# A change to a kernel

A Trainium2 kernel in Tile for eight cores. Each change is traced through the code before it is run; then its result is given, and at the end why.

## The inputs

From the reference program:

~~~python
D_MODEL = 1024
BATCH = 1
SEQ = 1024
DEPTH = 1
GRID_W = 64
CTX_LEN = 256
HEAD_DIM = 64
NA_HEADS = 8
NA_WIDTH = NA_HEADS * HEAD_DIM
NA_WIN_H = 8
NA_WIN_W = 16
HY_WIDTH = D_MODEL // 2
HY_ORDER = 2
HY_SHORT = 3
HY_EMB = 33
HY_BANDS = (HY_EMB - 1) // 2
HY_FFN = 64
HY_FAST_DECAY = 0.3
HY_SLOW_DECAY = 1.5
HY_TARGET = 1e-2
HY_FILTER_SCALE = 0.008
HY_PROJ = (HY_ORDER + 1) * HY_WIDTH
FFN_HIDDEN = -(-(8 * D_MODEL) // (3 * 256)) * 256
N_MOD = 6
ROPE_THETA = 10000.0
RMS_EPS = 1e-6
NEG_INF = -1e30
IN_SPLITS = (NA_WIDTH, 2 * NA_WIDTH, 3 * NA_WIDTH, 3 * NA_WIDTH + HY_WIDTH,
             3 * NA_WIDTH + 2 * HY_WIDTH, 3 * NA_WIDTH + HY_PROJ, 3 * NA_WIDTH + HY_PROJ + D_MODEL)
IN_WIDTH = 3 * NA_WIDTH + HY_PROJ + 2 * D_MODEL
kernel_name = 'hybrid_na_hyena_dit_block'
_drawn_inputs = setup_float32
def setup_float32(seed: int = 0) -> dict:
    key = jax.random.key(0)
    ks = jax.random.split(key, 32)
    f32 = jnp.float32
    def nrm(k, shape, scale):
        return jax.random.normal(k, shape, f32) * scale
    return {
        'x': nrm(ks[0], (BATCH, SEQ, D_MODEL), 1.0),
        'c': nrm(ks[1], (BATCH, D_MODEL), 1.0),
        'ctx': nrm(ks[2], (BATCH, CTX_LEN, D_MODEL), 1.0),
        'c_ctx': nrm(ks[3], (D_MODEL,), 1.0),
        'w_ada': nrm(ks[4], (DEPTH, D_MODEL, N_MOD * D_MODEL), D_MODEL ** -0.5),
        'b_ada': nrm(ks[5], (DEPTH, N_MOD * D_MODEL), 0.02),
        'norm1_g': 1.0 + nrm(ks[6], (DEPTH, D_MODEL), 0.02),
        'norm2_g': 1.0 + nrm(ks[7], (DEPTH, D_MODEL), 0.02),
        'w_in': nrm(ks[8], (DEPTH, D_MODEL, IN_WIDTH), D_MODEL ** -0.5),
        'na_rpb': nrm(ks[9], (DEPTH, NA_HEADS, 2 * NA_WIN_H - 1, 2 * NA_WIN_W - 1), 0.1),
        'hy_conv_w': nrm(ks[10], (DEPTH, HY_SHORT, HY_PROJ), HY_SHORT ** -0.5),
        'hy_conv_b': nrm(ks[11], (DEPTH, HY_PROJ), 0.02),
        'hy_ffn_w1': nrm(ks[12], (DEPTH, HY_EMB, HY_FFN), HY_EMB ** -0.5),
        'hy_ffn_b1': nrm(ks[13], (DEPTH, HY_FFN), 0.1),
        'hy_ffn_w2': nrm(ks[14], (DEPTH, HY_FFN, HY_FFN), HY_FFN ** -0.5),
        'hy_ffn_b2': nrm(ks[15], (DEPTH, HY_FFN), 0.1),
        'hy_sin_freq': 1.0 + nrm(ks[16], (DEPTH, HY_FFN), 0.05),
        'hy_ffn_w3': nrm(ks[17], (DEPTH, HY_FFN, 2 * HY_ORDER * HY_WIDTH), HY_FILTER_SCALE),
        'hy_bias': nrm(ks[18], (DEPTH, HY_ORDER, HY_WIDTH), 0.2),
        'w_na_o': nrm(ks[19], (DEPTH, NA_WIDTH, D_MODEL), NA_WIDTH ** -0.5),
        'w_hy_o': nrm(ks[20], (DEPTH, HY_WIDTH, D_MODEL), HY_WIDTH ** -0.5),
        'w_out': nrm(ks[21], (DEPTH, D_MODEL, D_MODEL), D_MODEL ** -0.5),
        'ffn_w1': nrm(ks[22], (DEPTH, D_MODEL, FFN_HIDDEN), D_MODEL ** -0.5),
        'ffn_w3': nrm(ks[23], (DEPTH, D_MODEL, FFN_HIDDEN), D_MODEL ** -0.5),
        'ffn_w2': nrm(ks[24], (DEPTH, FFN_HIDDEN, D_MODEL), FFN_HIDDEN ** -0.5),
        'final_g': 1.0 + nrm(ks[25], (D_MODEL,), 0.02),
    }
def setup_float32(seed=0):
    import zlib
    import numpy as np
    out = dict(_drawn_inputs(seed))
    spreads = {}
    factors = {'norm1_g': 3.081, 'norm2_g': 6.051, 'na_rpb': 8.0, 'final_g': 2.835}
    for name, (base, spread) in spreads.items():
        noise = np.random.default_rng([zlib.crc32(name.encode()), seed]).standard_normal(out[name].shape)
        drawn = base * np.exp(spread * noise) if base else spread * noise
        out[name] = __import__('jax').numpy.asarray(drawn.astype(out[name].dtype))
    for name, factor in factors.items():
        out[name] = (out[name] * factor).astype(out[name].dtype)
    return out
def setup_inputs():
    return {k: jnp.asarray(v).astype(jnp.bfloat16) for k, v in setup_float32(0).items()}
~~~

## The kernel

This version passes the check below.

~~~python
import math
import numpy as np
import ml_dtypes
import concourse.bass as bass
from concourse.libnrt import PhysicalAddress, get_dma_mask_from_physical, logical_to_physical_core_id
from concourse import mybir
F32 = mybir.dt.float32
BF = mybir.dt.bfloat16
ACT = mybir.ActivationFunctionType
ALU = mybir.AluOpType
AX = mybir.AxisListType
NEG = -1e30
NRING = 15
NR2 = 4
GROUPS = [list(range(8))]
COLWIN = (0, 8, 24, 32)
def input_shard_spec():
    return {
        "na_rpb": (None, ("core_a", "core_b", "hbm"), None, None),
        "hy_bias": (None, None, ("core_a", "core_b", "hbm")),
        "w_ada": (None, None, ("core_a", "core_b", "hbm")),
        "b_ada": (None, ("core_a", "core_b", "hbm")),
    }
def _bf(a):
    return np.ascontiguousarray(np.asarray(a, np.float32)).astype(ml_dtypes.bfloat16)
def _constants():
    out = {}
    ident = np.eye(128, dtype=np.float32)
    selqI = np.zeros((128, 64), np.float32)
    selqP = np.zeros((128, 64), np.float32)
    selkI = np.zeros((128, 64), np.float32)
    selkP = np.zeros((128, 64), np.float32)
    for d in range(64):
        selqI[d, d] = 0.125
        selkI[64 + d, d] = 1.0
        if d % 32 < 16:
            s, v = d + 16, -1.0
        else:
            s, v = d - 16, 1.0
        selqP[s, d] = 0.125 * v
        selkP[64 + s, d] = v
    out["sel"] = _bf(np.concatenate([ident, selqI, selqP, selkI, selkP], 1))
    t = np.arange(1024)
    inv = 10000.0 ** (-np.arange(16, dtype=np.float64) / 16)
    rows, cols = t // 64, t % 64
    ang = np.zeros((64, 1024))
    for d in range(64):
        pos = rows if d < 32 else cols
        ang[d] = pos * inv[d % 16]
    cs = np.concatenate([np.cos(ang), np.sin(ang)], 1)
    out["rope"] = np.concatenate([cs, cs], 0).astype(np.float32)
    augq = np.zeros((16, 1024), np.float32)
    order = t.reshape(2, 8, 4, 16)[:, ::-1].transpose(0, 2, 1, 3).reshape(-1)
    augq[rows[order], t] = 1.0
    start = np.clip(np.arange(16) - 4, 0, 8)
    augk = np.full((16, 1024), NEG, np.float32)
    for r in range(16):
        augk[r, (rows >= start[r]) & (rows < start[r] + 8)] = 0.0
    out["aug"] = _bf(np.concatenate([augq, augk], 1))
    out["neg"] = _bf(np.full((64, 736), NEG, np.float32))
    L = 1024
    tl = np.linspace(0.0, 1.0, L)
    w = 2.0 * math.pi * np.arange(L) / L
    bands = np.linspace(1e-4, 15, 16)
    z = np.concatenate([tl[:, None], np.cos(bands * w[:, None]), np.sin(-bands * w[:, None])], 1)
    zf = z.T.astype(np.float32)
    zh = zf.astype(ml_dtypes.bfloat16).astype(np.float32)
    out["z"] = _bf(np.concatenate([zh, zf - zh], 0))
    mn, mx = math.log(1e-2) / 1.5, math.log(1e-2) / 0.3
    deltas = np.abs(np.linspace(mn, mx, 512))
    decay = np.exp(-tl[:, None] * deltas) / 1024.0
    p = np.arange(128)[:, None]
    tile = np.arange(8)[None, :]
    tt = 256 * (tile % 4) + 2 * p + tile // 4
    out["decay"] = np.ascontiguousarray(decay[tt].reshape(128, 8, 8, 64).transpose(2, 0, 1, 3)).reshape(8, 128, 512).astype(np.float32)
    s = np.arange(512)
    f = np.arange(512)
    we = np.pi / 2048 * np.outer(2 * s, 2 * f + 1)
    wo = np.pi / 2048 * np.outer(2 * s + 1, 2 * f + 1)
    def blk(m):
        return m.reshape(4, 128, 512).transpose(1, 0, 2)
    ff = np.stack([blk(np.cos(we)), blk(np.sin(we)), blk(np.cos(wo)), blk(np.sin(wo))], 1)
    out["ff"] = _bf(ff.reshape(128, 4 * 4 * 512))
    fi = np.stack([blk(np.cos(we).T), blk(np.sin(we).T)], 1)
    out["fi"] = _bf(fi.reshape(128, 2 * 4 * 512))
    return out
def kernel(tc, ins, outs):
    nc = tc.nc
    out = outs[0]
    C = {k: nc.inline_tensor(v, name="cst_" + k) for k, v in _constants().items()}
    pid = nc.sync.partition_id()
    from contextlib import ExitStack
    W = {k: ins[k] for k in ins}
    w_in = W["w_in"][0].rearrange("(k p) n -> p k n", p=128)
    w_ada = W["w_ada"][0].rearrange("(k p) n -> p k n", p=128)
    es = ExitStack()
    s1p = ExitStack()
    per = es.enter_context(tc.sbuf_pool(name="per", bufs=1))
    wt = es.enter_context(tc.sbuf_pool(name="wt", bufs=NRING))
    ps1 = s1p.enter_context(tc.sbuf_pool(name="ps1", bufs=1))
    def wslot(shape, name, dt=BF):
        return wt.tile(shape, dt, name=name, tag="w")
    dr = es.enter_context(tc.tile_pool(name="dr", bufs=1, space=bass.MemoryType.DRAM))
    def P(shape, dt, name, pool=per, **k):
        return pool.tile(shape, dt, name=name, **k)
    s1 = ExitStack()
    sL0 = ExitStack()
    sA = sL0.enter_context(tc.sbuf_pool(name="sE", bufs=1))
    def dup(ap, n):
        return bass.AP(ap.tensor, ap.offset, [[0, n]] + [list(a) for a in ap.ap])
    ET = mybir.EngineType
    ms_ctx = ExitStack()
    ms_ctx.enter_context(tc.manual_schedule(engines={ET.PE, ET.Activation, ET.DVE, ET.Pool, ET.SP}))
    crow = P([16, 128], BF, "crow", ps1)
    nc.scalar.dma_start(out=crow[0:8, :], in_=W["c"][0].rearrange("(k p) -> k p", p=128))
    nc.scalar.dma_start(out=crow[8:16, :], in_=W["c_ctx"].rearrange("(k p) -> k p", p=128))
    xhs = [wslot([128, 4, 1024], "xh") for _ in range(2)]
    xt = [xhs[i // 4][:, i % 4] for i in range(8)]
    xd = W["x"][0].rearrange("(t p) d -> p t d", p=128)
    def load_x(h):
        nc.sync.dma_start(out=xhs[h // 2][:, 2 * (h % 2):2 * (h % 2) + 2], in_=xd[:, 2 * h:2 * h + 2])
    sel = P([128, 384], BF, "sel")
    nc.sync.dma_start(out=sel[:], in_=C["sel"][:, :])
    load_x(0)
    zt = P([66, 1024], BF, "zt", sA)
    nc.sync.dma_start(out=zt[:], in_=C["z"][:, :])
    load_x(1)
    wads = []
    for h in range(2):
        wads.append(wslot([128, 4, 768], "wad"))
        nc.sync.dma_start(out=wads[h][:], in_=w_ada[:, 4 * h:4 * h + 4, :])
    ident = sel[:, 0:128]
    selqI, selqP = sel[:, 128:192], sel[:, 192:256]
    selkI, selkP = sel[:, 256:320], sel[:, 320:384]
    wqk = wslot([128, 8, 6, 64], "wqk")
    wv = w_in[:, :, 0:3072].rearrange("p k (s n) -> p k s n", s=6)
    for sl in range(6):
        nc.sync.dma_start(out=wqk[:, :, sl, :], in_=wv[:, :, sl, bass.ds(pid * 64, 64)])
    frow = P([3, 128], BF, "frow", ps1)
    for i, nm in enumerate(("hy_sin_freq", "hy_ffn_b1", "hy_ffn_b2")):
        nc.gpsimd.dma_start(out=frow[i:i + 1, :].rearrange("a (g c) -> a g c", g=2), in_=W[nm][0:1, :].unsqueeze(1).to_broadcast([1, 2, 64]))
    w1b = P([66, 64], BF, "w1b", sA)
    nc.gpsimd.dma_start(out=w1b[:], in_=dup(W["hy_ffn_w1"][0], 2))
    w2b = P([128, 64], BF, "w2b", sA)
    nc.gpsimd.dma_start(out=w2b[:], in_=dup(W["hy_ffn_w2"][0], 2))
    bad = P([12, 128], BF, "bad", ps1)
    nc.gpsimd.dma_start(out=bad[:], in_=dup(W["b_ada"][0].rearrange("(b p) -> b p", p=128), 2))
    rows = P([24, 128], BF, "rows", ps1)
    for i, nm in enumerate(("norm1_g", "norm2_g")):
        nc.gpsimd.dma_start(out=rows[8 * i:8 * i + 8, :], in_=W[nm][0].rearrange("(k p) -> k p", p=128))
    nc.gpsimd.dma_start(out=rows[16:24, :], in_=W["final_g"].rearrange("(k p) -> k p", p=128))
    t1d = dr.tile([64, 736], BF, name="t1d")
    nc.gpsimd.dma_start(out=t1d[:], in_=C["neg"][:, :])
    hyb = P([1, 128], BF, "hyb", sA)
    nc.gpsimd.dma_start(out=hyb[:], in_=W["hy_bias"].rearrange("a b c -> a (b c)"))
    mh = P([128, 1], F32, "mh")
    nc.vector.memset(mh[:], -0.5)
    psS = s1.enter_context(tc.psum_pool(name="psS", bufs=2))
    psT = s1.enter_context(tc.psum_pool(name="psT", bufs=2))
    psM = s1.enter_context(tc.psum_pool(name="psM", bufs=2))
    alt = [0]
    def M(shape=(128, 512), dt=F32, name="M"):
        return psM.tile(list(shape), dt, name=name, tag="M")
    def T(shape=(128, 512), dt=F32, name="T"):
        return psT.tile(list(shape), dt, name=name, tag="T")
    def E(shape=(128, 512), dt=F32):
        alt[0] ^= 1
        return M(shape, dt) if alt[0] else T(shape, dt)
    warm = psS.tile([128, 1024], F32, name="warm", tag="S")
    def keep_warm(n):
        for i in range(n):
            nc.tensor.matmul(warm[:, 0:384], ident, sel[:], start=True, stop=True)
    junkA = P([128, 1024], BF, "junkA", sA)
    def stat(x_):
        ss = sA.tile([128, 1], F32, name="ss", tag="ss", bufs=12)
        nc.scalar.activation(junkA[:], x_, ACT.Square, accum_out=ss[:])
        ms = sA.tile([128, 1], F32, name="ms", tag="ms", bufs=12)
        nc.gpsimd.tensor_scalar(ms[:], ss[:], 1.0 / 1024, 1e-6, ALU.mult, ALU.add)
        rs = sA.tile([128, 1], F32, name="rs", tag="rs", bufs=12)
        nc.gpsimd.tensor_tensor(out=rs[:], in0=ms[:], in1=mh[:], op=ALU.pow)
        return rs
    hTs = [wslot([128, 8, 512], "hT") for _ in range(2)]
    rss = {}
    def scale(i):
        nc.vector.tensor_scalar(xt[i], xt[i], rss[i][:], None, ALU.mult)
    def trans(i, act=False):
        pT = E([128, 8, 128], BF)
        for k in range(8):
            nc.tensor.transpose(pT[:, k, :], xt[i][:, 128 * k:128 * k + 128], ident)
        o = hTs[i // 4][:, :, 128 * (i % 4):128 * (i % 4) + 128]
        if act:
            nc.scalar.copy(o, pT[:])
        else:
            nc.vector.tensor_copy(o, pT[:])
    idf = P([128, 128], F32, "idf")
    nc.vector.tensor_copy(idf[:], ident)
    keep_warm(4)
    pc0 = T([128, 16], BF)
    nc.tensor.transpose(pc0[:, 0:16], crow[:], ident[0:16, 0:16])
    sil = P([128, 16], F32, "sil")
    nc.scalar.activation(sil[:], pc0[:, 0:16], ACT.Silu)
    silq = P([128, 8, 2, 2], BF, "silq")
    sv = sil[:].rearrange("p (v k) -> p k v", v=2)
    nc.vector.tensor_copy(silq[:, :, 0, :], sv)
    nc.vector.tensor_tensor(out=silq[:, :, 1, :], in0=sv, in1=silq[:, :, 0, :], op=ALU.subtract)
    for i in range(4):
        rss[i] = stat(xt[i])
    pt = T([128, 28], BF)
    vec = P([128, 36], F32, "vec")
    fgc = vec[:, 28:36]
    nc.tensor.transpose(pt[:, 0:3], frow[:], ident[0:3, 0:3])
    nc.vector.tensor_copy(vec[:, 25:28], pt[:, 0:3])
    frq = P([128, 3], F32, "frq", sA)
    nc.vector.tensor_scalar(frq[:, 0:1], vec[:, 25:26], 1.0 / (2 * math.pi), None, ALU.mult)
    for i in range(2):
        nc.vector.tensor_tensor(out=frq[:, 1 + i:2 + i], in0=frq[:, 0:1], in1=vec[:, 26 + i:27 + i], op=ALU.mult)
    scale(0)
    scale(1)
    trans(0)
    p1 = psS.tile([128, 1024], F32, name="p1", tag="S")
    for g in range(2):
        nc.tensor.matmul(p1[64 * g:64 * g + 64, 0:512], w1b[:], zt[:, 512 * g:512 * g + 512], start=True, stop=True)
    MAGIC = 12582912.0
    SC = 6.283185
    def sin_layer(ps, i, name):
        u = P([128, 512], F32, "su", sA)
        nc.vector.tensor_scalar(u[:], ps[:, 0:512], frq[:, 0:1], frq[:, 1 + i:2 + i], ALU.mult, ALU.add)
        r = P([128, 512], F32, "sr", sA)
        nc.vector.tensor_scalar(r[:], u[:], MAGIC, MAGIC, ALU.add, ALU.subtract)
        nc.vector.tensor_tensor(out=u[:], in0=u[:], in1=r[:], op=ALU.subtract)
        h = P([128, 512], BF, name, sA)
        nc.scalar.activation(h[:], u[:], ACT.Sin, scale=SC)
        return h
    scale(2)
    trans(1)
    scale(3)
    trans(2)
    trans(3)
    pm = T([128, 6, 4])
    for b in range(6):
        for k in range(8):
            nc.tensor.matmul(pm[:, b, :], wads[k // 4][:, k % 4, 128 * b:128 * b + 128], silq[:, k].rearrange("p h v -> p (h v)"), start=(k == 0), stop=(k == 7))
    mlo = P([128, 6, 2], F32, "mlo")
    nc.vector.tensor_copy(mlo[:], pm[:, :, 2:4])
    mcol = P([128, 2, 6], F32, "mcol")
    nc.vector.tensor_tensor(out=mcol[:].rearrange("p v b -> p b v"), in0=pm[:, :, 0:2], in1=mlo[:], op=ALU.add)
    pmr = T([12, 128])
    nc.tensor.transpose(pmr[:, 0:128], mcol[:].rearrange("p v b -> p (v b)"), idf[:])
    mr = P([12, 128], F32, "mr", ps1)
    nc.vector.tensor_tensor(out=mr[:], in0=pmr[:, 0:128], in1=bad[:], op=ALU.add)
    for i in (0, 2):
        nc.vector.tensor_copy(xhs[1][0:12, i, 0:1], mr[:, 0:1])
    hid1 = sin_layer(p1, 0, "hid1")
    keep_warm(5)
    mg = P([12, 8, 128], F32, "mg", ps1)
    with tc.collective(replica_groups=GROUPS, shared_outs=[mg[:]], sems=1) as cc:
        inc = cc.remote_dma_broadcast_einops(mg[:], mr[:], remote_sem=cc.sems[0], repeat="R p f -> S p R f")
        cc.wait_inc(cc.sems[0], inc, acquire=[mg[:]])
    load_x(2)
    load_x(3)
    cwr = P([9, 128], BF, "cwr", ps1)
    cw9 = W["hy_conv_w"][0].rearrange("j (g n) -> (j g) n", g=3)
    for g in range(2):
        nc.sync.dma_start(out=cwr[:, 64 * g:64 * g + 64], in_=cw9[:, bass.ds(pid * 64, 64)])
    rope = wslot([128, 2048], "rope", F32)
    nc.sync.dma_start(out=rope[:], in_=C["rope"][:, :])
    call = wslot([128, 2, 1024], "call")
    nc.sync.dma_start(out=call[:], in_=W["ctx"][0].rearrange("(t p) d -> p t d", p=128))
    ctxt = [call[:, t2] for t2 in range(2)]
    xo = P([128, 1024], BF, "xo")
    nc.sync.dma_start(out=xo[:], in_=W["x"][0][bass.ds(pid * 128, 128), :])
    decay = P([128, 8, 64], F32, "decay", sA)
    nc.sync.dma_start(out=decay[:].rearrange("p a c -> p (a c)"), in_=C["decay"][:, :, :][bass.ds(pid, 1)][0])
    w3b = P([128, 4, 64], BF, "w3b", sA)
    w3d = W["hy_ffn_w3"][0].rearrange("h (a c) -> h a c", a=4)
    for g in range(2):
        nc.sync.dma_start(out=w3b[64 * g:64 * g + 64], in_=w3d[:, :, bass.ds(pid * 64, 64)])
    ffs = []
    for g in range(2):
        t_ = wslot([128, 2, 4, 512], "ff")
        nc.sync.dma_start(out=t_[:], in_=C["ff"][:, 4096 * g:4096 * g + 4096].rearrange("p (a b n) -> p a b n", a=2, b=4))
        ffs.append(t_)
    ff = [ffs[0][:, 0], ffs[0][:, 1], ffs[1][:, 0], ffs[1][:, 1]]
    cbb = P([128, 192], BF, "cbb", ps1)
    cbv = W["hy_conv_b"][0:1, :].rearrange("a (g n) -> a g n", g=3)
    nc.sync.dma_start(out=cbb[:].rearrange("p (g c) -> p g c", g=3), in_=cbv[0][:, bass.ds(pid * 64, 64)].partition_broadcast(128))
    q_aug = P([80, 1024], BF, "q_aug", ps1)
    k_aug = P([80, 1024], BF, "k_aug", ps1)
    nc.sync.dma_start(out=q_aug[64:80, :], in_=C["aug"][:, 0:1024])
    nc.sync.dma_start(out=k_aug[64:80, :], in_=C["aug"][:, 1024:2048])
    pt2 = M([128, 24], BF)
    nc.tensor.transpose(pt2[:, 0:24], rows[:], ident[0:24, 0:24])
    nc.vector.tensor_copy(vec[:, 0:16], pt2[:, 0:16])
    nc.vector.tensor_copy(fgc, pt2[:, 16:24])
    pmc = T([128, 8, 12])
    for r in range(8):
        nc.tensor.transpose(pmc[:, r, :], mg[:, r, :], idf[0:12, 0:12])
    modc = P([128, 2, 48], F32, "modc")
    nc.vector.tensor_copy(modc[:].rearrange("p v (i b) -> p i v b", b=6), pmc[:].rearrange("p i (v b) -> p i v b", v=2))
    g1v = vec[:, 0:8]
    aS = P([128, 2, 8], F32, "aS")
    for v in range(2):
        nc.vector.scalar_tensor_tensor(aS[:, v, :], modc[:, v, 8:16], 1.0, g1v, ALU.add, ALU.mult)
    shb = P([128, 2, 8, 2], BF, "shb")
    nc.vector.tensor_copy(shb[:, :, :, 0], modc[:, :, 0:8])
    nc.vector.tensor_tensor(out=shb[:, :, :, 1], in0=modc[:, :, 0:8], in1=shb[:, :, :, 0], op=ALU.subtract)
    wq0 = wqk[:].rearrange("p k s c -> p k (s c)")
    wqs = wslot([128, 8, 384], "wqs")
    for k in range(8):
        if k in (1, 4):
            nc.scalar.activation(wqs[:, k, :], wq0[:, k, :], ACT.Copy, scale=aS[:, 0, k:k + 1])
        else:
            nc.vector.tensor_scalar(wqs[:, k, :], wq0[:, k, :], aS[:, 0, k:k + 1], None, ALU.mult)
    keep_warm(6)
    pbi = T([128, 4, 2])
    for g in range(4):
        for k in range(8):
            wsl = wq0[:, k, 128 * g:128 * g + 128] if g < 3 else wq0[:, k, 64:192]
            nc.tensor.matmul(pbi[:, g, :], wsl, shb[:, g // 3, k, :], start=(k == 0), stop=(k == 7))
    pbc = P([128, 5], F32, "pbc")
    blo = P([128, 4], F32, "blo")
    nc.vector.tensor_copy(blo[:], pbi[:, :, 1])
    nc.vector.tensor_tensor(out=pbc[:, 0:4], in0=pbi[:, :, 0], in1=blo[:], op=ALU.add)
    nc.vector.tensor_scalar(pbc[:, 4:5], pbc[:, 0:1], 0.125, None, ALU.mult)
    a2 = P([128, 8], F32, "a2")
    nc.vector.scalar_tensor_tensor(a2[:], modc[:, 0, 32:40], 1.0, vec[:, 8:16], ALU.add, ALU.mult)
    modd = modc[:, 0, 16:48].rearrange("p (m k) -> p m k", m=4)
    wkc = P([128, 8, 128], BF, "wkc", sA)
    hcT = P([128, 8, 256], BF, "hcT", sA)
    kvc = P([128, 256], BF, "kvc", ps1)
    vc = P([128, 2, 64], BF, "vc", ps1)
    hTo = P([128, 8, 128], BF, "hTo")
    xon = P([128, 1024], BF, "xon", sA)
    kc = kvc[0:64, :]
    def ctx_a():
        for t2 in range(2):
            rss[8 + t2] = stat(ctxt[t2])
        for k in range(8):
            nc.vector.tensor_scalar(wkc[:, k, :], wq0[:, k, 64:192], aS[:, 1, k:k + 1], None, ALU.mult)
    def ctx_b():
        for t2 in range(2):
            nc.vector.tensor_scalar(ctxt[t2], ctxt[t2], rss[8 + t2][:], None, ALU.mult)
    def ctx_c():
        for t2 in range(2):
            pT = E([128, 8, 128], BF)
            for k in range(8):
                nc.tensor.transpose(pT[:, k, :], ctxt[t2][:, 128 * k:128 * k + 128], ident)
            nc.scalar.copy(hcT[:, :, 128 * t2:128 * t2 + 128], pT[:])
    def ctx_d():
        pkc = E([128, 256])
        for k in range(8):
            nc.tensor.matmul(pkc[:, 0:256], wkc[:, k, :], hcT[:, k, :], start=(k == 0), stop=(k == 7))
        nc.scalar.activation(kvc[:], pkc[:, 0:256], ACT.Identity, bias=pbc[:, 3:4])
    def ctx_e():
        pvc = E([128, 2, 64], BF)
        for t2 in range(2):
            nc.tensor.transpose(pvc[:, t2, :], kvc[64:128, 128 * t2:128 * t2 + 128], ident[64:128, 64:128])
        nc.vector.tensor_copy(vc[:], pvc[:])
    def own_a():
        rss[10] = stat(xo[:])
    def own_b():
        nc.vector.tensor_scalar(xon[:], xo[:], rss[10][:], None, ALU.mult)
    def own_c():
        pT = E([128, 8, 128], BF)
        for k in range(8):
            nc.tensor.transpose(pT[:, k, :], xon[:, 128 * k:128 * k + 128], ident)
        nc.scalar.copy(hTo[:], pT[:])
    qraw = P([64, 1024], BF, "qraw", ps1)
    qkc = P([128, 1024], BF, "qkc", ps1)
    qks = P([128, 1024], BF, "qks", ps1)
    upB = P([128, 1032], BF, "upB", ps1)
    upC = P([128, 1032], BF, "upC", ps1)
    dH = P([128, 3, 64], BF, "dH", ps1)
    dX = P([128, 3, 128], BF, "dX", ps1)
    hs = P([128, 8, 128], BF, "hs", sA)
    hm = P([128, 8, 128], BF, "hm", sA)
    for u_ in (upB, upC):
        nc.gpsimd.memset(u_[:, 0:1], 0.0)
        nc.gpsimd.memset(u_[:, 1025:1032], 0.0)
    def conv_taps():
      pt3 = E([128, 9], BF)
      nc.tensor.transpose(pt3[:, 0:9], cwr[:], ident[0:9, 0:9])
      nc.vector.tensor_copy(vec[:, 16:25], pt3[:, 0:9])
      for j in range(3):
        nc.gpsimd.tensor_scalar(dH[64:128, j, :], ident[64:128, 64:128], vec[64:128, 16 + 3 * j:17 + 3 * j], None, ALU.mult)
        for g in range(2):
            hs_ = slice(64 * g, 64 * g + 64)
            nc.gpsimd.tensor_scalar(dX[hs_, j, :], ident[hs_, :], vec[hs_, 17 + g + 3 * j:18 + g + 3 * j], None, ALU.mult)
    hd = P([128, 8, 4, 64], BF, "hd", sA)
    def taps_of(tl):
        par, b = tl // 4, tl % 4
        hf = b // 2
        lo = 256 * (b % 2)
        lhs = hid2[64 * hf:64 * hf + 64, lo:lo + 256].rearrange("h (p two) -> h p two", two=2)[:, :, par]
        ph = E([128, 256])
        nc.tensor.matmul(ph[:, 0:256], lhs, w3b[64 * hf:64 * hf + 64].rearrange("h a c -> h (a c)"), start=True, stop=True)
        nc.vector.tensor_tensor(
            out=hd[:, tl], in0=ph[:, 0:256].rearrange("p (a c) -> p a c", a=4),
            in1=decay[:, tl, :].unsqueeze(1).to_broadcast([128, 4, 64]), op=ALU.mult)
    def bias_rows():
        rp = W["na_rpb"][:, :, :, :]
        for c_lo, c_hi in ((0, 8), (8, 16), (16, 32), (32, 48), (48, 57), (57, 64)):
            n = c_hi - c_lo
            c0 = COLWIN[c_lo // 16]
            st = min(max(c_lo - 8, 0), 48)
            mid = 8 <= c_lo < 57
            src = bass.AP(rp.tensor, rp.offset + st - c_lo + 15, [[31, 15], [0 if mid else -1, n], [1, 16]])
            dst = bass.AP(t1d.tensor, c_lo * 736 + 4 * 32 + st - c0, [[32, 15], [737 if mid else 736, n], [1, 16]])
            nc.gpsimd.dma_start(out=dst, in_=src)
    def proj(n, grp):
        pp = pS[n][0 if grp < 2 else 1][:, 0 if grp else 1, :]
        for k in range(8):
            nc.tensor.matmul(pp, wqs[:, k, 128 * grp:128 * grp + 128], hTs[n][:, k, :], start=(k == 0), stop=(k == 7))
        return pp
    def ev_B(n, pp):
        nc.scalar.activation(upB[:, 1 + 512 * n:513 + 512 * n], pp, ACT.Identity, bias=pbc[:, 1:2])
    def ev_C(n, pp):
        nc.vector.tensor_scalar(upC[:, 1 + 512 * n:513 + 512 * n], pp, pbc[:, 2:3], None, ALU.add)
    def ev_q(n, pp):
        tk = slice(512 * n, 512 * n + 512)
        nc.scalar.activation(qraw[:, tk].rearrange("d (b r c) -> d r b c", b=4, r=8), pp[0:64].rearrange("d (r b c) -> d r b c", b=4, r=8)[:, ::-1], ACT.Identity, bias=pbc[0:64, 4:5], scale=0.125)
        nc.vector.scalar_tensor_tensor(qkc[:, tk], pp, pbc[:, 0:1], rope[:, 512 * n:512 * n + 512], ALU.add, ALU.mult)
        nc.vector.scalar_tensor_tensor(qks[:, tk], pp, pbc[:, 0:1], rope[:, 1024 + 512 * n:1536 + 512 * n], ALU.add, ALU.mult)
    p2 = psS.tile([128, 1024], F32, name="p2", tag="S")
    for g in range(2):
        gs = slice(64 * g, 64 * g + 64)
        nc.tensor.matmul(p2[gs, 0:512], w2b[gs, :], hid1[gs, :], start=True, stop=True)
    pS = {0: [psS.tile([128, 2, 512], F32, name="S", tag="S") for _ in range(2)]}
    for i in (4, 5, 6):
        rss[i] = stat(xt[i])
    hid2 = sin_layer(p2, 1, "hid2")
    pp = proj(0, 1)
    ev_B(0, pp)
    rss[7] = stat(xt[7])
    scale(4)
    scale(5)
    trans(4)
    trans(5)
    scale(6)
    scale(7)
    pp = proj(0, 2)
    trans(6)
    trans(7)
    ev_C(0, pp)
    pp = proj(0, 0)
    ev_q(0, pp)
    bias_rows()
    Bt = P([128, 8, 384], BF, "Bt", ps1)
    for half in range(2):
        for b in range(4):
            d0 = 4 if half == 0 else 0
            src = bass.AP(t1d.tensor, 16 * b * 736 + d0 * 32, [[32, 8], [736, 16], [1, 384]])
            nc.sync.dma_start(out=Bt[:, half * 4 + b, :], in_=src)
    fi = wslot([128, 2, 4, 512], "fi")
    nc.sync.dma_start(out=fi[:], in_=C["fi"][:, :].rearrange("p (a b n) -> p a b n", a=2, b=4))
    pS[1] = [psS.tile([128, 2, 512], F32, name="S", tag="S") for _ in range(2)]
    pp = proj(1, 1)
    ev_B(1, pp)
    ctx_a()
    for tl in (0, 1, 2):
        taps_of(tl)
    pp = proj(1, 2)
    ev_C(1, pp)
    ctx_b()
    own_a()
    conv_taps()
    ctx_c()
    for tl in (3, 4, 5):
        taps_of(tl)
    own_b()
    pp = proj(1, 0)
    for tl in (6, 7):
        taps_of(tl)
    nc.vector.memset(hd[0:1, 0, 2:4, :], 0.0)
    hybs = P([1, 128], F32, "hybs", sA)
    nc.vector.tensor_scalar(hybs[:], hyb[:], 1.0 / 1024, None, ALU.mult)
    nc.vector.tensor_tensor(out=hd[0:1, 0, 0:2, :], in0=hd[0:1, 0, 0:2, :], in1=hybs[:].rearrange("p (a c) -> p a c", a=2), op=ALU.add)
    hdv = hd[:].rearrange("p t (d a) c -> p t d (a c)", d=2)
    ev_q(1, pp)
    nc.vector.tensor_tensor(out=hs[:], in0=hdv[:, :, 0, :], in1=hdv[:, :, 1, :], op=ALU.add)
    nc.vector.tensor_tensor(out=hm[:], in0=hdv[:, :, 0, :], in1=hdv[:, :, 1, :], op=ALU.subtract)
    ctx_d()
    own_c()
    ctx_e()
    vst = P([64, 4, 512], BF, "vst", ps1)
    for cb in range(4):
        nc.gpsimd.tensor_copy(vst[0:64, cb, :].rearrange("d (r c) -> d r c", c=32), upB[0:64, 1:1025].rearrange("d (r c) -> d r c", c=64)[:, :, COLWIN[cb]:COLWIN[cb] + 32])
    ms_ctx.close()
    for k in range(8):
        nc.gpsimd.tensor_scalar(hTo[:, k, :], hTo[:, k, :], aS[:, 0, k:k + 1], modc[:, 0, k:k + 1], ALU.mult, ALU.add)
    yR = P([128, 8, 128], BF, "yR")
    nc.vector.tensor_copy(yR[:, 0, 0:1], qkc[:, 1023:1024])
    gw = []
    for g in range(4):
        t_ = wslot([128, 8, 512], "gw")
        nc.sync.dma_start(out=t_[:], in_=w_in[:, :, 3072 + 512 * g:3584 + 512 * g])
        gw.append(t_)
    wo = []
    for g in range(2):
        t_ = wslot([128, 8, 512], "wo")
        nc.sync.dma_start(out=t_[0:64], in_=W["w_na_o"][0].rearrange("(h p) n -> p h n", p=64)[:, :, 512 * g:512 * g + 512])
        nc.sync.dma_start(out=t_[64:128], in_=W["w_hy_o"][0].rearrange("(h p) n -> p h n", p=64)[:, :, 512 * g:512 * g + 512])
        wo.append(t_)
    wout = []
    for g in range(2):
        t_ = wslot([128, 8, 512], "wout")
        nc.sync.dma_start(out=t_[:], in_=W["w_out"][0].rearrange("(k p) n -> p k n", p=128)[:, :, 512 * g:512 * g + 512])
        wout.append(t_)
    for n in range(2):
        tk = slice(512 * n, 512 * n + 512)
        for dst, sI, sP in ((q_aug, selqI, selqP), (k_aug, selkI, selkP)):
            pr = T([64, 512])
            nc.tensor.matmul(pr[:], sI, qkc[:, tk], start=True, stop=False)
            nc.tensor.matmul(pr[:], sP, qks[:, tk], start=False, stop=True)
            if sI is selqI:
                nc.scalar.copy(dst[0:64, tk].rearrange("d (b r c) -> d r b c", b=4, r=8), pr[:].rearrange("d (r b c) -> d r b c", b=4, r=8)[:, ::-1])
            else:
                nc.scalar.copy(dst[0:64, tk], pr[:])
    zH = P([128, 8, 64], BF, "zH", ps1)
    zX = P([128, 8, 128], BF, "zX", ps1)
    def taps(u_, b, par, j):
        s_ = 256 * b + par + j
        return u_[:, s_:s_ + 256].rearrange("c (p two) -> c p two", two=2)[:, :, 0]
    pC = M([128, 8, 64])
    for tl in range(8):
        for j in range(3):
            nc.tensor.matmul(pC[:, tl, :], taps(upB[64:128], tl % 4, tl // 4, j), dH[64:128, j, :], start=(j == 0), stop=(j == 2))
    nc.vector.tensor_tensor(out=zH[:], in0=pC[:], in1=cbb[:, 0:64].unsqueeze(1).to_broadcast([128, 8, 64]), op=ALU.add)
    for par in range(2):
        pB = M([128, 4, 128])
        for b in range(4):
            for j in range(3):
                nc.tensor.matmul(pB[:, b, :], taps(upC, b, par, j), dX[:, j, :], start=(j == 0), stop=(j == 2))
        nc.vector.tensor_tensor(out=zX[:, 4 * par:4 * par + 4, :], in0=pB[:], in1=cbb[:, 64:192].unsqueeze(1).to_broadcast([128, 4, 128]), op=ALU.add)
    KK = P([128, 2, 2, 2, 4, 64], BF, "KK", ps1)
    for j in range(4):
        pk = E([128, 4, 128])
        for kind, src in enumerate((hs, hm, hs, hm)):
            par = kind // 2
            for b in range(4):
                nc.tensor.matmul(pk[:, kind, :], ff[kind][:, b, 128 * j:128 * j + 128], src[:, par * 4 + b, :], start=(b == 0), stop=(b == 3))
        od = sA.tile([128, 2, 128], F32, name="kod", tag="kod", bufs=2)
        nc.scalar.copy(od[:], pk[:, 2:4, :])
        for o in range(2):
            ev = pk[:, 0:2, 64 * o:64 * o + 64]
            ov = od[:, :, 64 * o:64 * o + 64]
            nc.vector.tensor_tensor(out=KK[:, o, :, 0, j, :], in0=ev, in1=ov, op=ALU.add)
            nc.vector.tensor_tensor(out=KK[:, o, :, 1, j, :], in0=ev, in1=ov, op=ALU.subtract)
    sL0.close()
    sA = s1.enter_context(tc.sbuf_pool(name="sL", bufs=1, reuse_waits="tile"))
    wq = wq0
    pv = T([128, 16, 64], BF)
    for cb in range(4):
        for rc in range(4):
            nc.tensor.transpose(pv[:, cb * 4 + rc, :], vst[0:64, cb, 128 * rc:128 * rc + 128], ident[0:64, 0:64])
    Vw = P([128, 16, 64], BF, "Vw", sA)
    nc.vector.tensor_copy(Vw[:], pv[:])
    yT = P([64, 2, 1024], BF, "yT", sA)
    sg = P([128, 16, 128], BF, "sg")
    def gate(g):
        pg = M([128, 4, 128])
        for c in range(4):
            for k in range(8):
                nc.tensor.matmul(pg[:, c, :], gw[g][:, k, 128 * c:128 * c + 128], hTo[:, k, :], start=(k == 0), stop=(k == 7))
        th = sA.tile([128, 4, 128], BF, name="th", tag="th", bufs=2)
        nc.scalar.activation(th[:], pg[:], ACT.Tanh, scale=0.5)
        nc.vector.tensor_scalar(sg[:, 4 * g:4 * g + 4, :], th[:], 0.5, 0.5, ALU.mult, ALU.add)
    def long_conv(zin, o, name):
        U = P([128, 2, 2, 4, 64], BF, "U", sA)
        fw = P([128, 4, 4, 64], BF, "fw", sA)
        for jj in range(2):
            pf = M([128, 2, 4, 64])
            for j2 in range(2):
                j = 2 * jj + j2
                for kind in range(4):
                    par = kind // 2
                    for b in range(4):
                        nc.tensor.matmul(pf[:, j2, kind, :], ff[kind][:, b, 128 * j:128 * j + 128], zin(par * 4 + b), start=(b == 0), stop=(b == 3))
            nc.scalar.copy(fw[:, :, 2 * jj:2 * jj + 2, :], pf[:].rearrange("p j k c -> p k j c"))
        gate(o)
        nc.vector.tensor_tensor(out=U[:, 0], in0=fw[:, 0:2], in1=fw[:, 2:4], op=ALU.add)
        nc.vector.tensor_tensor(out=U[:, 1], in0=fw[:, 0:2], in1=fw[:, 2:4], op=ALU.subtract)
        Uf = U[:].rearrange("p s k j c -> p s k (j c)")
        PC = P([128, 2, 2, 256], BF, "PC", sA)
        PS = P([128, 2, 2, 256], BF, "PS", sA)
        Kf = KK[:, o].rearrange("p k s j c -> p k s (j c)")
        nc.vector.tensor_tensor(out=PC[:], in0=Uf, in1=Kf[:, 0].unsqueeze(2).to_broadcast([128, 2, 2, 256]), op=ALU.mult)
        nc.vector.tensor_tensor(out=PS[:], in0=Uf, in1=Kf[:, 1].unsqueeze(2).to_broadcast([128, 2, 2, 256]), op=ALU.mult)
        Y = P([128, 2, 2, 256], BF, "Y", sA)
        nc.vector.tensor_tensor(out=Y[:, :, 0, :], in0=PC[:, :, 0, :], in1=PS[:, :, 1, :], op=ALU.subtract)
        nc.vector.tensor_tensor(out=Y[:, :, 1, :], in0=PS[:, :, 0, :], in1=PC[:, :, 1, :], op=ALU.add)
        Z = P([128, 2, 2, 4, 64], BF, "Z", sA)
        Zf = Z[:].rearrange("p s k j c -> p s k (j c)")
        nc.vector.tensor_tensor(out=Zf[:, 0], in0=Y[:, 0], in1=Y[:, 1], op=ALU.add)
        nc.vector.tensor_tensor(out=Zf[:, 1], in0=Y[:, 0], in1=Y[:, 1], op=ALU.subtract)
        py = M([128, 8, 64])
        for par in range(2):
            for b in range(4):
                n = 0
                for k in range(2):
                    mat = fi[:, k] if par == 0 else ff[2 + k]
                    for j in range(4):
                        nc.tensor.matmul(py[:, par * 4 + b, :], mat[:, j, 128 * b:128 * b + 128], Z[:, par, k, j, :], start=(n == 0), stop=(n == 7))
                        n += 1
        return py
    py = long_conv(lambda tl: zH[:, tl, :], 0, "0")
    z1 = P([128, 8, 64], BF, "z1", sA)
    nc.vector.tensor_tensor(out=z1[:], in0=py[:], in1=zX[:, :, 0:64], op=ALU.mult)
    py = long_conv(lambda tl: z1[:, tl, :], 1, "1")
    yh = P([128, 8, 64], BF, "yh", sA)
    nc.vector.tensor_tensor(out=yh[:], in0=py[:], in1=zX[:, :, 64:128], op=ALU.mult)
    pyt = M([64, 8, 128], BF)
    for tl in range(8):
        nc.tensor.transpose(pyt[:, tl, :], yh[:, tl, :], ident)
    yhv = yT[:, 1, :].rearrange("d (b p two) -> d two b p", two=2, p=128)
    for par in range(2):
        eng = nc.vector.tensor_copy if par else nc.scalar.copy
        eng(yhv[:, par], pyt[:, 4 * par:4 * par + 4, :])
    yv = yT[:].rearrange("d a (s t) -> d a s t", s=8)
    with tc.collective(replica_groups=GROUPS, shared_outs=[yR[:]], sems=1) as cc:
        inc = cc.remote_dma_broadcast_einops(yR[64:128], yv[:, 1], remote_sem=cc.sems[0], rearrange="R P S F -> S P R F")
        cc.wait_inc(cc.sems[0], inc, acquire=[yR[64:128]])
    def attn_tile(tile_):
        half, cb = tile_ // 4, tile_ % 4
        def qv(t_, n):
            return t_[0:n, 128 * tile_:128 * tile_ + 128]
        S = psS.tile([128, 1024], F32, name="S", tag="S")
        kv = k_aug[:, :].rearrange("d (r c) -> d r c", c=64)[:, 4 * half:4 * half + 12, COLWIN[cb]:COLWIN[cb] + 32]
        nc.tensor.matmul(S[:, 0:384], qv(q_aug, 80), kv, start=True, stop=False)
        nc.tensor.matmul(S[:, 0:384], ident, Bt[:, tile_, :], start=False, stop=True)
        nc.tensor.matmul(S[:, 384:512], qv(qraw, 64), kc[:, 0:128], start=True, stop=True)
        nc.tensor.matmul(S[:, 512:640], qv(qraw, 64), kc[:, 128:256], start=True, stop=True)
        nm = sA.tile([128, 1], F32, name="nm", tag="nm", bufs=3)
        nc.vector.tensor_reduce(out=nm[:], in_=S[:, 0:640], axis=AX.X, op=ALU.max, negate=True)
        Pt = sA.tile([128, 640], BF, name="Pt", tag="Pt", bufs=2)
        sm = sA.tile([128, 1], F32, name="sm", tag="sm", bufs=3)
        nc.scalar.activation(Pt[:], S[:, 0:640], ACT.Exp, bias=nm[:], accum_out=sm[:])
        ri = sA.tile([128, 1], F32, name="ri", tag="ri", bufs=3)
        nc.vector.reciprocal(ri[:], sm[:])
        nc.vector.tensor_scalar(Pt[:], Pt[:], ri[:], None, ALU.mult)
        pT = T([128, 5, 128], BF)
        for i in range(5):
            nc.tensor.transpose(pT[:, i, :], Pt[:, 128 * i:128 * i + 128], ident)
        PT = sA.tile([128, 5, 128], BF, name="PT", tag="PT", bufs=2)
        if tile_ % 2:
            nc.vector.tensor_copy(PT[:], pT[:])
        else:
            nc.scalar.copy(PT[:], pT[:])
        po = T([64, 128])
        for i in range(5):
            lhs = Vw[:, cb * 4 + half + i, :] if i < 3 else vc[:, i - 3, :]
            nc.tensor.matmul(po[:, 0:128], lhs, PT[:, i, :], start=(i == 0), stop=(i == 4))
        dst = yT[:, 0, :].rearrange("d (r c) -> d r c", c=64)[:, 8 * half:8 * half + 8, 16 * cb:16 * cb + 16]
        return nc.scalar.copy(dst, po[:, 0:128].rearrange("d (r c) -> d r c", c=16)[:, ::-1])
    for tile_ in range(8):
        na_done = attn_tile(tile_)
    def behind(later, earlier):
        tc.add_manual_dep(later.ins, earlier.ins.name, mybir.DependencyInfo(mybir.DependencyClass.Sync, mybir.DependencyReason.DATA), reason="short queues for the exchanges")
    yv = yT[:].rearrange("d a (s t) -> d a s t", s=8)
    with tc.collective(replica_groups=GROUPS, shared_outs=[yR[:]], sems=1) as cc:
        inc = cc.remote_dma_broadcast_einops(yR[0:64], yv[:, 0], remote_sem=cc.sems[0], rearrange="R P S F -> S P R F")
        cc.wait_inc(cc.sems[0], inc, acquire=[yR[0:64]])
    xoT = P([128, 8, 128], BF, "xoT")
    px = M([128, 8, 128], BF)
    for k in range(8):
        nc.tensor.transpose(px[:, k, :], xo[:, 128 * k:128 * k + 128], ident)
    nc.vector.tensor_copy(xoT[:], px[:])
    gate(2)
    gate(3)
    s1.close()
    s1p.close()
    s2 = ExitStack()
    sB = s2.enter_context(tc.sbuf_pool(name="sB", bufs=1, reuse_waits="tile"))
    psB = s2.enter_context(tc.psum_pool(name="psB", bufs=4, reuse_waits="tile"))
    def B(shape=(128, 512), dt=F32, name="B"):
        return psB.tile(list(shape), dt, name=name, tag="B")
    def K(shape=(128, 512), dt=F32, name="K"):
        return psB.tile(list(shape), dt, name=name, tag="K")
    w1c, w3c, w2c = [], [], []
    wt2 = s2.enter_context(tc.sbuf_pool(name="wt2", bufs=NR2, reuse_waits="tile"))
    nsl = [0]
    def ffn_slot(shape, name):
        nsl[0] += 1
        if 6 < nsl[0] <= 6 + NR2:
            return wt2.tile(shape, BF, name=name, tag="w2")
        return wslot(shape, name)
    w1d = W["ffn_w1"][0].rearrange("(k p) n -> p k n", p=128)
    w3d_ = W["ffn_w3"][0].rearrange("(k p) n -> p k n", p=128)
    fl = []
    for g in range(6):
        n = 512 if g < 5 else 256
        for lst, d in ((w1c, w1d), (w3c, w3d_)):
            t_ = ffn_slot([128, 8, n], "wf")
            ld = nc.sync.dma_start(out=t_[:], in_=d[:, :, 512 * g:512 * g + n])
            if 3 <= len(fl) < 6:
                behind(ld, fl[-2])
            elif len(fl) >= 6:
                behind(ld, na_done)
            fl.append(ld)
            lst.append(t_)
    w2d = W["ffn_w2"][0].rearrange("(k p) n -> p k n", p=128)
    for g in range(6):
        n = 4 if g < 5 else 2
        t_ = ffn_slot([128, n, 1024], "w2")
        behind(nc.sync.dma_start(out=t_[:], in_=w2d[:, 4 * g:4 * g + n, :]), na_done)
        w2c.append(t_)
    HV = (slice(0, 64), slice(64, 128))
    def bc(ap, n=64):
        return ap.unsqueeze(2).to_broadcast([128, ap.shape[1], n])
    onem = P([128, 128], BF, "onem", sB)
    nc.vector.memset(onem[:], 1.0 / 1024)
    epst = P([128, 1], F32, "epst", sB)
    nc.vector.memset(epst[:], 1e-6)
    sqj = P([128, 1], F32, "sqj", sB)
    def sqrt_table(after):
        nc.scalar.activation(sqj[:], after, ACT.Sqrt, bias=epst[:], scale=0.0)
    sqrt_table(sg[:, 15, 127:128])
    g2f = P([128, 8], F32, "g2f", sB)
    nc.gpsimd.tensor_tensor(out=g2f[:], in0=modd[:, 3, :], in1=fgc, op=ALU.mult)
    mT = P([128, 8, 128], BF, "mT", sB)
    for g in range(4):
        pa = K([128, 2, 128])
        pb = K([128, 2, 128])
        for c in range(2):
            cs = slice(256 * (g % 2) + 128 * c, 256 * (g % 2) + 128 * c + 128)
            for i in range(8):
                nc.tensor.matmul(pa[:, c, :], wo[g // 2][0:64, i, cs], yR[0:64, i, :], start=(i == 0), stop=(i == 7))
            for i in range(8):
                nc.tensor.matmul(pb[:, c, :], wo[g // 2][64:128, i, cs], yR[64:128, i, :], start=(i == 0), stop=(i == 7))
        ma = sB.tile([128, 2, 128], BF, name="ma", tag="ma", bufs=2)
        mb = sB.tile([128, 2, 128], BF, name="mb", tag="mb", bufs=2)
        nc.vector.tensor_tensor(out=ma[:], in0=pa[:], in1=sg[:, 2 * g:2 * g + 2, :], op=ALU.mult)
        nc.vector.tensor_tensor(out=mb[:], in0=pb[:], in1=sg[:, 8 + 2 * g:10 + 2 * g, :], op=ALU.mult)
        nc.vector.tensor_tensor(out=mT[:, 2 * g:2 * g + 2, :], in0=ma[:], in1=mb[:], op=ALU.add)
    x1T = P([128, 2, 8, 64], F32, "x1T", sB)
    x1f = P([128, 2, 8, 64], F32, "x1f", sB)
    sq = P([128, 2, 8, 64], BF, "sq", sB)
    x1a = P([128, 2, 8, 64], F32, "x1a", sB)
    h2T = P([128, 8, 128], BF, "h2T", sB)
    rb = P([128, 2, 64], F32, "rb", sB)
    for h, hv in enumerate(HV):
        pss = K([128, 64])
        for c in range(8):
            po = B([128, 64])
            for k in range(8):
                nc.tensor.matmul(po[:, 0:64], wout[c // 4][:, k, 128 * (c % 4):128 * (c % 4) + 128], mT[:, k, hv], start=(k == 0), stop=(k == 7))
            nc.vector.scalar_tensor_tensor(x1T[:, h, c, :], po[:, 0:64], modd[:, 0, c:c + 1], xoT[:, c, hv], ALU.mult, ALU.add)
            nc.scalar.activation(sq[:, h, c, :], x1T[:, h, c, :], ACT.Square)
            if c % 4 == 3:
                nc.gpsimd.tensor_tensor(out=x1a[:, h, c - 3:c + 1], in0=x1T[:, h, c - 3:c + 1], in1=bc(a2[:, c - 3:c + 1]), op=ALU.mult)
        for c in range(8):
            nc.tensor.matmul(pss[:, 0:64], onem[:], sq[:, h, c, :], start=(c == 0), stop=(c == 7))
        rd = sB.tile([128, 64], F32, name="rd", tag="rd", bufs=2)
        nc.scalar.activation(rd[:], pss[:, 0:64], ACT.Sqrt, bias=epst[:])
        nc.vector.reciprocal(rb[:, h, :], rd[:])
        for cs in (slice(0, 4), slice(4, 8)):
            xn = sB.tile([128, 4, 64], F32, name="xn", tag="xn", bufs=2)
            nc.vector.tensor_tensor(out=xn[:], in0=x1a[:, h, cs], in1=rb[:, h, :].unsqueeze(1).to_broadcast([128, 4, 64]), op=ALU.mult)
            nc.vector.tensor_tensor(out=h2T[:, cs, hv], in0=xn[:], in1=bc(modd[:, 1, cs]), op=ALU.add)
        nc.gpsimd.tensor_tensor(out=x1f[:, h], in0=x1T[:, h], in1=bc(fgc), op=ALU.mult)
    hidT = P([128, 22, 128], BF, "hidT", sB)
    FULL = (slice(0, 128),)
    pus, pws = {}, {}
    def ffn_mm(g, hv):
        nb = 4 if g < 5 else 2
        if g not in pus:
            pus[g] = K([128, nb, 128])
            pws[g] = K([128, nb, 128])
        for ps, wl in ((pus[g], w1c), (pws[g], w3c)):
            for c in range(nb):
                for k in range(8):
                    nc.tensor.matmul(ps[:, c, hv], wl[g][:, k, 128 * c:128 * c + 128], h2T[:, k, hv], start=(k == 0), stop=(k == 7))
    def ffn_act(g):
        nb = 4 if g < 5 else 2
        sl_ = sB.tile([128, 4, 128], BF, name="sl", tag="sl", bufs=2)
        nc.scalar.activation(sl_[:, 0:nb, :], pus.pop(g)[:], ACT.Silu)
        nc.vector.tensor_tensor(out=hidT[:, 4 * g:4 * g + nb, :], in0=pws.pop(g)[:], in1=sl_[:, 0:nb, :], op=ALU.mult)
    for hv in HV:
        for g in range(2):
            ffn_mm(g, hv)
            if hv is HV[1]:
                ffn_act(g)
    for g in range(2, 6):
        ffn_mm(g, FULL[0])
        ffn_act(g)
    sqrt_table(hidT[:, 21, 127:128])
    ev = [wslot([128, 4, 1024], "ev") for _ in range(2)]
    for e_ in ev:
        nc.gpsimd.memset(e_[:], 0.0)
    od_ = out[0].rearrange("(r h p) d -> h p r d", h=2, p=64)
    def second_half(h, hv):
        pst = B([64, 1])
        ptk = [K([64, 4, 128]), K([64, 4, 128])]
        sq2 = sB.tile([128, 8, 64], BF, name="sq2", tag="sq2", bufs=2)
        xfs = []
        def tr(c):
            nc.tensor.transpose(ptk[c // 4][:, c % 4, :], xfs[c][:], idf[:])
            nc.tensor.matmul(pst[:, 0:1], sq2[:, c, :], onem[:, 0:1], start=(c == 0), stop=(c == 7))
        for c in range(8):
            po = B([128, 64])
            for j in range(22):
                nc.tensor.matmul(po[:, 0:64], w2c[j // 4][:, j % 4, 128 * c:128 * c + 128], hidT[:, j, hv], start=(j == 0), stop=(j == 21))
            x2 = sB.tile([128, 64], F32, name="x2", tag="x2", bufs=3)
            xf = sB.tile([128, 64], F32, name="xf", tag="xf", bufs=3)
            xfs.append(xf)
            nc.vector.scalar_tensor_tensor(x2[:], po[:, 0:64], modd[:, 3, c:c + 1], x1T[:, h, c, :], ALU.mult, ALU.add)
            nc.vector.scalar_tensor_tensor(xf[:], po[:, 0:64], g2f[:, c:c + 1], x1f[:, h, c, :], ALU.mult, ALU.add)
            nc.scalar.activation(sq2[:, c, :], x2[:], ACT.Square)
            if c:
                tr(c - 1)
        tr(7)
        rs3 = sB.tile([64, 1], F32, name="rs3", tag="rs3", bufs=2)
        rd3 = sB.tile([64, 1], F32, name="rd3", tag="rd3", bufs=2)
        nc.scalar.activation(rd3[:], pst[:, 0:1], ACT.Sqrt, bias=epst[0:64])
        nc.vector.reciprocal(rs3[:], rd3[:])
        y = P([64, 1024], BF, "y%d" % h, sB)
        nc.scalar.activation(y[:, 0:512], ptk[0][:].rearrange("p a b -> p (a b)"), ACT.Copy, scale=rs3[:])
        nc.vector.tensor_scalar(y[:, 512:1024], ptk[1][:].rearrange("p a b -> p (a b)"), rs3[:], None, ALU.mult)
        return y
    def send(cc, h, hv, y):
        evs = [ev[0][hv], ev[1][hv]]
        for arm in tc.SwitchCoreId([mybir.EngineType.Pool], n=256):
            me = arm.logical % 8
            dst = PhysicalAddress.from_phys(logical_to_physical_core_id(arm.logical - me, arm.node_id_4), node_id=arm.node_id_4)
            assert dst.rid == arm.pa.rid
            if me:
                cc.remote_dma(ev[me // 4][hv, me % 4, :], y[:], remote_sem=cc.sems[h], pid=dst.pnc, routing_id=dst.rid,
                              dma_engine_mask=get_dma_mask_from_physical(arm.pa.phys, dst.phys))
            else:
                if h == 0:
                    cc.wait_entry_barrier(synchronizes=[])
                tot = 0
                for r in range(1, 8):
                    src = logical_to_physical_core_id(arm.logical + r, arm.node_id_4)
                    tot += get_dma_mask_from_physical(src, arm.pa.phys).bit_count()
                cc.wait_inc(cc.sems[h], tot, acquire=evs)
    ys = [second_half(h, hv) for h, hv in enumerate(HV)]
    with tc.collective(replica_groups=GROUPS, shared_outs=[ev[0][:], ev[1][:]], sems=2) as cc:
        for h, hv in enumerate(HV):
            send(cc, h, hv, ys[h])
    for h, hv in enumerate(HV):
        nc.scalar.dma_start(out=od_[h, :, 0, :], in_=ys[h][:])
        nc.sync.dma_start(out=od_[h, :, 1:4], in_=ev[0][hv, 1:4])
        nc.sync.dma_start(out=od_[h, :, 4:8], in_=ev[1][hv])
    s2.close()
    es.close()
~~~

## The check

Each version is built for the chip and then run in the instruction-level simulator with its race detector on. The run must end, and the outputs must be finite and agree with the reference within bounds. A version can fail by a data race, a semaphore race, a deadlock, NaN or inf, wrong values, a read of memory that it has not written, or a refusal by the build. The simulator fills memory that was never written with NaN and refuses most reads of bytes that still belong to an earlier tile. Tile gives a tile its slot at its first write; tiles of one tag take their slots in the order in which the code first writes them, while other ready work may be reordered; a deadlock over slots is found when the kernel is built. The race detector takes semaphore waits and drains, with what follows from them, as order. Queue order serves between TensorE's matmuls and transposes, except in the row-tile case below; on another engine it does not order a compute instruction's write after an earlier compute instruction's read, whatever the distance. It also counts as data races, when nothing orders them, two engines on one PSUM bank and 32-partition quadrant, reads included; two matmuls from different row tiles of one tiling mode into one bank and quadrant; and two Pool instructions in which different Q7 cores both read or both write the same 16 partitions, the cores being counted from each operand's start partition. A wait on an engine's compute instruction covers its earlier compute instructions. Most reads of SBUF or PSUM bytes last written under another tensor's name are refused, padding included.

## Change 1, to the kernel above

~~~diff
--- before.py
+++ after.py
@@ -149,8 +149,6 @@
     for i, nm in enumerate(("norm1_g", "norm2_g")):
         nc.gpsimd.dma_start(out=rows[8 * i:8 * i + 8, :], in_=W[nm][0].rearrange("(k p) -> k p", p=128))
     nc.gpsimd.dma_start(out=rows[16:24, :], in_=W["final_g"].rearrange("(k p) -> k p", p=128))
-    t1d = dr.tile([64, 736], BF, name="t1d")
-    nc.gpsimd.dma_start(out=t1d[:], in_=C["neg"][:, :])
     hyb = P([1, 128], BF, "hyb", sA)
     nc.gpsimd.dma_start(out=hyb[:], in_=W["hy_bias"].rearrange("a b c -> a (b c)"))
     mh = P([128, 1], F32, "mh")
@@ -235,7 +233,6 @@
     trans(1)
     scale(3)
     trans(2)
-    trans(3)
     pm = T([128, 6, 4])
     for b in range(6):
         for k in range(8):
@@ -250,8 +247,11 @@
     nc.vector.tensor_tensor(out=mr[:], in0=pmr[:, 0:128], in1=bad[:], op=ALU.add)
     for i in (0, 2):
         nc.vector.tensor_copy(xhs[1][0:12, i, 0:1], mr[:, 0:1])
+    trans(3)
     hid1 = sin_layer(p1, 0, "hid1")
-    keep_warm(5)
+    keep_warm(3)
+    t1d = dr.tile([64, 736], BF, name="t1d")
+    nc.gpsimd.dma_start(out=t1d[:], in_=C["neg"][:, :])
     mg = P([12, 8, 128], F32, "mg", ps1)
     with tc.collective(replica_groups=GROUPS, shared_outs=[mg[:]], sems=1) as cc:
         inc = cc.remote_dma_broadcast_einops(mg[:], mr[:], remote_sem=cc.sems[0], repeat="R p f -> S p R f")
@@ -426,22 +426,21 @@
         gs = slice(64 * g, 64 * g + 64)
         nc.tensor.matmul(p2[gs, 0:512], w2b[gs, :], hid1[gs, :], start=True, stop=True)
     pS = {0: [psS.tile([128, 2, 512], F32, name="S", tag="S") for _ in range(2)]}
-    for i in (4, 5, 6):
+    for i in (4, 5, 6, 7):
         rss[i] = stat(xt[i])
-    hid2 = sin_layer(p2, 1, "hid2")
     pp = proj(0, 1)
     ev_B(0, pp)
-    rss[7] = stat(xt[7])
     scale(4)
     scale(5)
     trans(4)
+    scale(6)
     trans(5)
-    scale(6)
     scale(7)
     pp = proj(0, 2)
     trans(6)
     trans(7)
     ev_C(0, pp)
+    hid2 = sin_layer(p2, 1, "hid2")
     pp = proj(0, 0)
     ev_q(0, pp)
     bias_rows()
@@ -464,13 +463,13 @@
     ctx_b()
     own_a()
     conv_taps()
-    ctx_c()
     for tl in (3, 4, 5):
         taps_of(tl)
-    own_b()
     pp = proj(1, 0)
+    ctx_c()
     for tl in (6, 7):
         taps_of(tl)
+    own_b()
     nc.vector.memset(hd[0:1, 0, 2:4, :], 0.0)
     hybs = P([1, 128], F32, "hybs", sA)
     nc.vector.tensor_scalar(hybs[:], hyb[:], 1.0 / 1024, None, ALU.mult)
~~~

### Trace

1. Hunks in order.
 - `t1d` and its fill leave the early Pool DMA list.
 - `trans(3)` leaves its place before `pm` (tags "T"/"M", `hTs[0]` columns 384:512).
 - `trans(3)` returns after the `xhs[1][0:12, i, 0:1]` copies. `keep_warm(5)` becomes `keep_warm(3)`, and `t1d` with its fill now sits just before the first collective.
 - `stat(xt[7])` joins the loop, `scale(6)` precedes `trans(5)`, and `hid2 = sin_layer(p2, 1, "hid2")` moves from before `proj(0, 1)` to after `ev_C(0, pp)` (tag "S", DVE and ScalarE queues).
 - `ctx_c()` moves behind `proj(1, 0)` and `own_b()` behind the last `taps_of`.

2. `t1d`: does anything touch it before its fill? The first other writer is `bias_rows()`, whose `dst` is built on `t1d.tensor`. It comes after `ev_q(0, pp)`, well below the new fill, and the `Bt` loads follow it. The fill still precedes both in the code on the same tensor, so the same write-after-write and read-after-write edges exist. Closed by position.

3. `trans(3)`: `alt` starts at 0, so trans(0) is M, trans(1) T, trans(2) M, trans(3) T, unchanged. The first writes of tag "T" (two slots) now run pc0, pt, trans(1), pm, pmr, trans(3), pmc. pm needs pt gone; its reader `vec[:, 25:28]` is earlier on DVE. pmr needs trans(1) gone, copied earlier on DVE. trans(3) needs pm gone, read by `mlo` and `mcol`, both above it. pmc needs pmr gone, whose reader is the `mr` add. Every release lies above its successor. The data is also ready, since `scale(3)` stays above, and `proj(0, 1)` reads `hTs[0]` far below.

4. `keep_warm(3)` only writes `warm`, which no instruction reads. Fewer repetitions change no value.

5. Statistics: `ss`, `ms` and `rs` have 12 buffers, and indices 0 to 10 make 11 tiles. `rss[7]` is produced before `scale(7)`. `scale(6)` before `trans(5)` touches another slice, `xt[6]`. These are harmless.

6. Tag "S": `psS` has bufs=2, each tile [128,1024] F32 = 4 KiB, two banks. With "T" and "M" at two banks each, the eight banks are full, so only two S slots exist. First writes in code order are warm, p1, p2, pS[0][0], pS[0][1].
 - p2 is written after the last keep_warm(6) and can take warm's slot.
 - `proj(0, 1)` writes `pS[0][0][:, 0]` and can take p1's slot, since p1's reader, the first `sin_layer`, is above.
 - `proj(0, 2)` selects index 1 (`0 if grp < 2 else 1`), so it is the first write of pS[0][1]. It needs p2 or pS[0][0] released.

7. Is either released by then? pS[0][0] is still to be written by `proj(0, 0)` (index 1 of its middle dimension) and read by `ev_q(0, pp)`, both below. p2's only reader is `nc.vector.tensor_scalar(u[:], ps[:, 0:512], ...)` in `sin_layer`. Before the change that stood above `proj(0, 1)`, so the slot was freed in time. Now it stands after `ev_C(0, pp)`.

8. Can DVE reach that read early? The region runs under `tc.manual_schedule(engines={ET.PE, ET.Activation, ET.DVE, ET.Pool, ET.SP})`, closed only after `vst`, so PE and DVE are named as hand-ordered there. DVE's order is scale(4), scale(5), copy of trans(4), scale(6), copy of trans(5), scale(7), copies of trans(6) and trans(7), ev_C, then the read of p2. PE's order is p2, proj(0,1), trans(4), trans(5), proj(0,2), trans(6), trans(7).
 - proj(0,2) waits for the release of p2, hence for the DVE read.
 - That read stands behind the copy of trans(6), which waits for PE to pass proj(0,2), and behind `ev_C`, which reads proj(0,2)'s own result `pp`.
 This is a closed ring. No third S slot breaks it, and the Trainium skill's PSUM page gives 8 banks per partition, so there is no spare space either.

9. Would a scheduler free to reorder escape? The read of p2 needs only p2's matmuls and `frq`, so hoisting it would free the slot; the explicit manual schedule speaks against that. How the builder implements manual order is not printed.

10. The last hunk: `ctx_c()` still follows `ctx_b()`, and `ctx_d` comes later. `own_b()` follows `own_a()` and precedes `own_c()`. `proj(1, 0)` fills `pS[1][0]`, read by `ev_q(1, pp)`. E tiles alternate with readers directly behind each writer. Nothing further arises.

11. Weighing: only the moved second `sin_layer` matters. pS[0][1] needs a slot whose holder is released only by work queued behind a consumer of pS[0][1]. This cycle is the same on every run under the manual order, and it would be found when the kernel is built. The forecast is a deadlock over the PSUM slots of tag "S".

Verdict before the run: it deadlocks (chance of passing: 5 in 100).

### Result

The version deadlocked.

~~~text
concourse.bass_interp.DeadlockException: Deadlock detected!
Tile S_460 (needed by I-518, InstMatmult from kernel.py::413) is waiting for a slot of tag 'S' (without tag= or offset=, a tile's tag is its name) of pool 'psS' (bufs=2); all of that tag's slots are held by S_459, p2_456.
Tile wo_755 (needed by I-756, InstDMACopy from kernel.py::500) is waiting for a slot of tag 'w' of pool 'wt' (bufs=15); all of that tag's slots are held by call_341, ff_350, ff_352, fi_580, gw_744, gw_746, gw_748, gw_750, hT_163, hT_164, rope_339, wo_752, wqk_127, wqs_381, xh_116.
If the tiles on a line above must be live at the same time, raise bufs= for their tag or give some of them another tag.
Core 0, ins I-519, InstMatmult from kernel.py::413 deadlocked waiting for instruction I-518, InstMatmult from kernel.py::413 to start in instruction I-519
Core 0, ins I-520, InstMatmult from kernel.py::413 deadlocked waiting for instruction I-519, InstMatmult from kernel.py::413 to start in instruction I-520
Core 0, ins I-527, InstMatmult from kernel.py::187 deadlocked waiting for instruction I-525, InstMatmult from kernel.py::413 to start in instruction I-527
Core 0, ins I-528, InstMatmult from kernel.py::187 deadlocked waiting for instruction I-527, InstMatmult from kernel.py::187 to start in instruction I-528
Core 0, ins I-529, InstMatmult from kernel.py::187 deadlocked waiting for instruction I-527, InstMatmult from kernels/tile_own_9
~~~

## Trying a fix

Steps 6 to 8 found this ring: I-518 is the first write of S_460, pS[0][1], while S_459, pS[0][0], and p2_456 hold both slots. I-527, likely trans(6), waits for I-525. wo_755 is a consequence. The p2 read must precede proj(0, 2)'s dependents; after scale(7) suffices.

~~~diff
--- before.py
+++ after.py
@@ -437,9 +437,9 @@
     trans(5)
     scale(7)
+    hid2 = sin_layer(p2, 1, "hid2")
     pp = proj(0, 2)
     trans(6)
     trans(7)
     ev_C(0, pp)
-    hid2 = sin_layer(p2, 1, "hid2")
     pp = proj(0, 0)
     ev_q(0, pp)
~~~

On DVE the p2 read now follows only scales 4 to 7 and the copies of trans(4) and trans(5), none of which needs proj(0, 2). The slot therefore frees before I-518. No tile is added, and su and sr keep their order. A later slip, in the moved ctx_c or trans(3), could still have been hidden, but their tag T and M releases count out in order, so a pass is likely. Chance of passing: 90 in 100.

The patched version passed the check.

The pass confirms that reading `p2` before `proj(0, 2)` breaks the ring; the patched version was not run on a chip. The patch cures the fault, giving up the `sin_layer` place after `ev_C(0, pp)`: `ev_C` and the copies of `trans(6)` and `trans(7)` now queue behind it. "must precede" holds only while `p2` keeps tag "S". Naming `trans(6)` remains an inference. The other hunks passed together, and none was tested alone.

## Why change 1 failed

The deciding rule is that tag "S" has two slots, given in code order at first write, while the manual schedule keeps each engine's order. It comes from the code, the check's description and the message. In the passing kernel the same `sin_layer` call stood before `proj(0, 1)`, so nothing ahead of the read of `p2` on DVE depended on `pS[0][1]`, and `p2` was released in time.

On a chip. The build stops while the instructions are being ordered, so no program exists and nothing reaches a chip.

The trace in hindsight. Steps 6 to 8 decided it: they named the waiting tile `pS[0][1]`, both holders, and the DVE read queued behind the result of `proj(0, 2)`. Recounted, the "S" sequence, the eight banks, the `trans` tags and the 11 statistics tiles agree with the code.

Step 8's words on a third "S" slot hold only in the sense that none exists: with a third slot, `pS[0][1]` would not need the slot of `p2`, since `warm` and `p1` are both released by then.

Step 8 took the manual schedule as fixed order, and step 9 noted that its implementation is not printed. The failing result bears the assumption out: the read of `p2` was not hoisted to free the slot. The patched version passed with that read placed ahead by hand.

To carry over. When a tile's last reader is moved later in a hand-ordered schedule, list its tag's first writes against bufs and check that the reader does not now queue behind a consumer of the tile waiting for that slot.
